# A change to a kernel

A Trainium2 kernel in Tile for eight cores. Each change is traced through the code before it is run; then its result is given, and at the end why.

## The reference

~~~python
import math
import jax, jax.numpy as jnp
from jax import lax
import numpy as np
D_MODEL = 1024
BATCH = 1
SEQ = 2048
DEPTH = 1
MIX_WIDTH = D_MODEL
CONV_WIDTH = MIX_WIDTH // 2
SSM_WIDTH = MIX_WIDTH - CONV_WIDTH
CONV_KERNEL = 31
SSM_GROUP = 16
SSM_GROUPS = SSM_WIDTH // SSM_GROUP
SSM_STATE = 64
IN_COLS = 2 * CONV_WIDTH + SSM_WIDTH
FFN_HIDDEN = ((8 * D_MODEL + 3 * 256 - 1) // (3 * 256)) * 256
DT_MIN = 1e-3
DT_MAX = 1e-1
NORM_EPS = 1e-6
kernel_name = "hybrid_conformer_s5_parallel_encoder"
def rms_norm(x, g):
    xf = x.astype(jnp.float32)
    y = xf * lax.rsqrt(jnp.mean(xf * xf, axis=-1, keepdims=True) + NORM_EPS)
    return (y * g.astype(jnp.float32)).astype(x.dtype)
def layer_norm(x, g, b):
    xf = x.astype(jnp.float32)
    mu = jnp.mean(xf, axis=-1, keepdims=True)
    var = jnp.mean(jnp.square(xf - mu), axis=-1, keepdims=True)
    y = (xf - mu) * lax.rsqrt(var + NORM_EPS)
    return (y * g.astype(jnp.float32) + b.astype(jnp.float32)).astype(x.dtype)
def depthwise_conv(h, w, b):
    c = h.shape[-1]
    y = lax.conv_general_dilated(
        h, w[:, None, :].astype(h.dtype), window_strides=(1,),
        padding=[(CONV_KERNEL // 2, CONV_KERNEL // 2)],
        dimension_numbers=("NWC", "WIO", "NWC"), feature_group_count=c)
    return y + b.astype(h.dtype)
def _linear_combine(e1, e2):
    a1, b1 = e1
    a2, b2 = e2
    return a2 * a1, a2 * b1 + b2
def s5_direction(u_c, a_re, a_im, log_dt, b_re, b_im, c_re, c_im, reverse):
    f32 = jnp.float32
    lam = lax.complex(a_re.astype(f32), a_im.astype(f32))
    dt = jnp.exp(log_dt.astype(f32))[:, None]
    a_bar = jnp.exp(lam * dt)
    b_bar = ((a_bar - 1.0) / lam)[:, :, None] * lax.complex(b_re.astype(f32), b_im.astype(f32))
    bu = jnp.einsum("blgh,gph->blgp", u_c, b_bar)
    a_seq = jnp.broadcast_to(a_bar, (1, u_c.shape[1]) + a_bar.shape)
    _, states = lax.associative_scan(_linear_combine, (a_seq, bu), reverse=reverse, axis=1)
    c_mat = lax.complex(c_re.astype(f32), c_im.astype(f32))
    return jnp.real(jnp.einsum("blgp,ghp->blgh", states, c_mat))
def s5_mixer(u, a_re, a_im, log_dt, b_re, b_im, c_re, c_im, d_skip, glu_w, glu_b):
    bsz, length, _ = u.shape
    uf = u.astype(jnp.float32).reshape(bsz, length, SSM_GROUPS, SSM_GROUP)
    u_c = uf.astype(jnp.complex64)
    y_fwd = s5_direction(u_c, a_re[0], a_im[0], log_dt[0], b_re[0], b_im[0], c_re[0], c_im[0], False)
    y_bwd = s5_direction(u_c, a_re[1], a_im[1], log_dt[1], b_re[1], b_im[1], c_re[1], c_im[1], True)
    y = (y_fwd + y_bwd).reshape(bsz, length, SSM_WIDTH) + d_skip.astype(jnp.float32) * uf.reshape(bsz, length, SSM_WIDTH)
    z = jax.nn.gelu(y)
    z = z * jax.nn.sigmoid(z @ glu_w.astype(jnp.float32) + glu_b.astype(jnp.float32))
    return z.astype(u.dtype)
def setup_float32(seed: int = 0) -> dict:
    key = jax.random.key(0)
    ks = jax.random.split(key, 24)
    f32 = jnp.float32
    L2 = (DEPTH, 2)
    def nrm(k, shape, scale):
        return jax.random.normal(k, shape, f32) * scale
    def gain(k, shape):
        return 1.0 + 0.05 * jax.random.normal(k, shape, f32)
    n_idx = jnp.arange(SSM_STATE, dtype=f32)
    a_im_base = jnp.broadcast_to(math.pi * n_idx, L2 + (SSM_GROUPS, SSM_STATE))
    return {
        "x": jax.random.normal(ks[0], (BATCH, SEQ, D_MODEL), f32),
        "mix_norm_pre": gain(ks[1], (DEPTH, D_MODEL)),
        "mix_norm_post": gain(ks[2], (DEPTH, D_MODEL)),
        "w_in": nrm(ks[3], (DEPTH, D_MODEL, IN_COLS), D_MODEL ** -0.5),
        "conv_dw_w": nrm(ks[4], (DEPTH, CONV_KERNEL, CONV_WIDTH), CONV_KERNEL ** -0.5),
        "conv_dw_b": nrm(ks[5], (DEPTH, CONV_WIDTH), 0.02),
        "conv_ln_g": gain(ks[6], (DEPTH, CONV_WIDTH)),
        "conv_ln_b": nrm(ks[7], (DEPTH, CONV_WIDTH), 0.02),
        "ssm_a_re": -0.5 + 0.01 * jax.random.normal(ks[8], L2 + (SSM_GROUPS, SSM_STATE), f32),
        "ssm_a_im": a_im_base + 0.01 * jax.random.normal(ks[9], L2 + (SSM_GROUPS, SSM_STATE), f32),
        "ssm_log_dt": jax.random.uniform(ks[10], L2 + (SSM_GROUPS,), f32, math.log(DT_MIN), math.log(DT_MAX)),
        "ssm_b_re": nrm(ks[11], L2 + (SSM_GROUPS, SSM_STATE, SSM_GROUP), (2 * SSM_GROUP) ** -0.5),
        "ssm_b_im": nrm(ks[12], L2 + (SSM_GROUPS, SSM_STATE, SSM_GROUP), (2 * SSM_GROUP) ** -0.5),
        "ssm_c_re": nrm(ks[13], L2 + (SSM_GROUPS, SSM_GROUP, SSM_STATE), (2 * SSM_STATE) ** -0.5),
        "ssm_c_im": nrm(ks[14], L2 + (SSM_GROUPS, SSM_GROUP, SSM_STATE), (2 * SSM_STATE) ** -0.5),
        "ssm_d": nrm(ks[15], (DEPTH, SSM_WIDTH), 1.0),
        "ssm_glu_w": nrm(ks[16], (DEPTH, SSM_WIDTH, SSM_WIDTH), SSM_WIDTH ** -0.5),
        "ssm_glu_b": nrm(ks[17], (DEPTH, SSM_WIDTH), 0.02),
        "w_out": nrm(ks[18], (DEPTH, MIX_WIDTH, D_MODEL), MIX_WIDTH ** -0.5),
        "ffn_norm_pre": gain(ks[19], (DEPTH, D_MODEL)),
        "ffn_norm_post": gain(ks[20], (DEPTH, D_MODEL)),
        "ffn_w_gate": nrm(ks[21], (DEPTH, D_MODEL, FFN_HIDDEN), D_MODEL ** -0.5),
        "ffn_w_up": nrm(ks[22], (DEPTH, D_MODEL, FFN_HIDDEN), D_MODEL ** -0.5),
        "ffn_w_down": nrm(ks[23], (DEPTH, FFN_HIDDEN, D_MODEL), FFN_HIDDEN ** -0.5),
    }
def reference_float32(x, mix_norm_pre, mix_norm_post, w_in, conv_dw_w, conv_dw_b, conv_ln_g, conv_ln_b,
              ssm_a_re, ssm_a_im, ssm_log_dt, ssm_b_re, ssm_b_im, ssm_c_re, ssm_c_im, ssm_d,
              ssm_glu_w, ssm_glu_b, w_out, ffn_norm_pre, ffn_norm_post, ffn_w_gate, ffn_w_up,
              ffn_w_down):
    for layer in range(DEPTH):
        h = rms_norm(x, mix_norm_pre[layer])
        proj = h @ w_in[layer]
        conv_val = proj[..., :CONV_WIDTH]
        conv_gate = proj[..., CONV_WIDTH:2 * CONV_WIDTH]
        u = proj[..., 2 * CONV_WIDTH:]
        c = conv_val * jax.nn.sigmoid(conv_gate)
        c = depthwise_conv(c, conv_dw_w[layer], conv_dw_b[layer])
        c = jax.nn.silu(layer_norm(c, conv_ln_g[layer], conv_ln_b[layer]))
        s = s5_mixer(u, ssm_a_re[layer], ssm_a_im[layer], ssm_log_dt[layer], ssm_b_re[layer],
                     ssm_b_im[layer], ssm_c_re[layer], ssm_c_im[layer], ssm_d[layer],
                     ssm_glu_w[layer], ssm_glu_b[layer])
        mixed = jnp.concatenate([c, s.astype(c.dtype)], axis=-1) @ w_out[layer]
        x = x + rms_norm(mixed, mix_norm_post[layer])
        h = rms_norm(x, ffn_norm_pre[layer])
        f = (jax.nn.silu(h @ ffn_w_gate[layer]) * (h @ ffn_w_up[layer])) @ ffn_w_down[layer]
        x = x + rms_norm(f, ffn_norm_post[layer])
    return x
_drawn_inputs = setup_float32
def setup_float32(seed=0):
    import zlib
    import numpy as np
    out = dict(_drawn_inputs(seed))
    spreads = {}
    factors = {'conv_ln_b': 4.017,
     'ssm_a_re': 200.0,
     'ssm_glu_b': 8.0,
     'ssm_a_im': 34.608,
     'ssm_log_dt': 37.296,
     'ssm_b_re': 48.248,
     'ssm_b_im': 48.28,
     'ssm_c_re': 47.488,
     'ssm_c_im': 48.432}
    for name, (base, spread) in spreads.items():
        noise = np.random.default_rng([zlib.crc32(name.encode()), seed]).standard_normal(out[name].shape)
        drawn = base * np.exp(spread * noise) if base else spread * noise
        out[name] = __import__('jax').numpy.asarray(drawn.astype(out[name].dtype))
    for name, factor in factors.items():
        out[name] = (out[name] * factor).astype(out[name].dtype)
    return out
def setup_inputs():
    return {k: jnp.asarray(v).astype(jnp.bfloat16) for k, v in setup_float32(0).items()}
def reference(**inputs):
    out = reference_float32(**{k: v.astype(jnp.float32) for k, v in inputs.items()})
    return jax.tree.map(lambda v: v.astype(jnp.bfloat16), out)
~~~

## The kernel

This version passes the check below. Parts that the changes do not touch are left out, as marked.

~~~python
import contextlib
import numpy as np
import ml_dtypes
import concourse.bass as bass
import concourse.tile as tile
from concourse import mybir
from concourse.libnrt import PhysicalAddress, get_dma_mask_from_physical, logical_to_physical_core_id
F32 = mybir.dt.float32
BF16 = mybir.dt.bfloat16
ALU = mybir.AluOpType
ACTF = mybir.ActivationFunctionType
NB = 2
T = 8 * NB
NC = 2048 // T
NK = T + 1 + NC
EPS = 1e-6
TWO_PI = 2.0 * np.pi
SIN_SCALE = 6.283185
MAGIC = 1.5 * 2.0 ** 23
def input_shard_spec():
    s8 = ("core_a", "core_b", "hbm")
    return {
        "conv_dw_w": (None, None, s8),
        "conv_dw_b": (None, s8),
    }
def kernel(tc, ins, outs):
    nc = tc.nc
    out = outs[0]
    PE, DVE, ACT, POOL = nc.tensor, nc.vector, nc.scalar, nc.gpsimd
    groups = [list(range(8))]
    ident_np = np.eye(128, dtype=np.float32)
    mask16_np = np.zeros((128, 16), np.float32)
    mask16_np[np.arange(128), np.arange(128) % 16] = 1.0
    shift_np = np.zeros((128, 352), np.float32)
    shift_np[np.arange(128), np.arange(128) + 112] = 1.0
    kk_np = np.tile(np.concatenate([np.arange(T + 1), T * np.arange(NC)]).astype(np.float32)[None], (128, 1))
    consts_np = np.concatenate([ident_np, mask16_np, shift_np, kk_np], axis=1).astype(ml_dtypes.bfloat16)
    NCON = consts_np.shape[1]
    consts_d = nc.inline_tensor(consts_np, name="consts_d")
    sync_dep = mybir.DependencyInfo(mybir.DependencyClass.Sync, mybir.DependencyReason.SCHED_ONLY)
    def after(load, inst):
        tc.add_manual_dep(load.ins, inst.ins.name, sync_dep, reason="keeps the DMA engines free for a send")
    with tc.sbuf_pool(name="sb", bufs=1) as sb, \
# ... lines 44 to 47 left out
        ea = early_stack.enter_context(tc.sbuf_pool(name="ea", bufs=1))
        def bank(dt=F32, cols=512):
            return psp.tile([128, cols], dt, name="ps", tag="ps")
        def slow(eng, out_, in_):
            return eng.dma_start(out=out_, in_=in_, allow_slow_non_contiguous=True)
        def chan_vec(name, n, behind=None):
            t_ = sb.tile([128, n], BF16, name="v_" + name)
            ld = slow(nc.sync, t_[:], ins[name][0].rearrange("(k p) -> p k", p=128))
            if behind is not None:
                after(ld, behind)
            return t_
        def chan_load(name, pat, behind):
            t_ = sb.tile([128, 4], BF16, name="v_" + name)
            after(slow(nc.sync, t_[:], ins[name][0].rearrange(pat, c=4)), behind)
            return t_
        QO, QN = 16, 56
        T0 = ea.tile([16, QN + 8, 4], BF16, name="T0")
        POOL.memset(T0[:], 0.0)
        pid = nc.sync.partition_id()
        mine = bass.ds(pid, 1)
        pid_g = POOL.partition_id()
        mine_g = bass.ds(pid_g, 1)
        consts = sb.tile([128, NCON], BF16, name="consts")
        nc.scalar.dma_start(out=consts[:], in_=consts_d[:])
        ident = consts[:, 0:128]
        mask16 = consts[:, 128:144]
        shift = consts[:, 144:496]
        kk = consts[:, 496:496 + NK]
        slow(nc.scalar, T0[:, QO:QO + 31, :], ins["conv_dw_w"][0].rearrange("k (h c) -> h k c", c=4))
        ACT.preload_act_table_set("exp_and_others")
        X = sb.tile([128, 2, 1024], BF16, name="X")
        xv = ins["x"][0].rearrange("(t n r) d -> r n t d", t=2, n=128, r=8)
        for t in range(2):
            nc.sync.dma_start(out=X[:, t, :], in_=xv[mine, :, t, :].rearrange("o n d -> (o n) d"))
        winv = ins["w_in"][0].rearrange("(k p) c -> p k c", p=128)
        win = {}
        def win_load(sec):
            win[sec] = ea.tile([128, 8, 512], BF16, name=f"win{sec}")
            for h in range(2 if sec else 1):
                ks = slice(4 * h, 4 * h + 4) if sec else slice(0, 8)
                nc.sync.dma_start(out=win[sec][:, ks], in_=winv[:, ks, sec:sec + 512])
        win_u = [ea.tile([128, 4, 512], BF16, name=f"win_u{i}") for i in range(2)]
        def win_u_load(i):
            nc.sync.dma_start(out=win_u[i][:], in_=winv[:, 4 * i:4 * i + 4, 1024:1536])
        a_raw = sb.tile([128, 2, 4], BF16, name="a_raw")
        ldt = sb.tile([128, 4], BF16, name="ldt")
        Bt = ea.tile([128, 2, 4, 16], BF16, name="Bt")
        Crow = ea.tile([128, 2, 64], BF16, name="Crow")
# ... lines 96 to 106 left out
        half_pi = sb.tile([128, 1], F32, name="half_pi")
        POOL.memset(half_pi[:], float(np.pi / 2))
        mhalf = sb.tile([128, 2], F32, name="mhalf")
        POOL.memset(mhalf[:], -0.5)
        ones = sb.tile([128, 128], BF16, name="ones")
# ... lines 112 to 121 left out
        dc0 = sb.tile([16, 4], BF16, name="dc0")
        slow(nc.sync, dc0[:], dv[mine].rearrange("o h c -> (o h) c"))
        win_load(0)
        junk = sb.tile([128, 1024], BF16, name="junk")
        def rstd_of(ss, parts, eps, name):
            r = wk.tile([128, 1], F32, name="rs_" + name)
            m = wk.tile([128, 1], F32, name="rm_" + name)
            if parts == 2:
                DVE.scalar_tensor_tensor(out=m[:], in0=ss[:, 0:1], scalar=eps, in1=ss[:, 1:2],
                                         op0=ALU.add, op1=ALU.add)
            else:
                DVE.tensor_scalar(out=m[:], in0=ss[:, 0:1], scalar1=eps, scalar2=None, op0=ALU.add)
            POOL.tensor_tensor(out=r[:], in0=m[:], in1=mhalf[:, 0:1], op=ALU.pow)
            return r
        def square_sum(src, ss, i, j=0):
            ACT.activation(out=junk[:, j:j + src.shape[-1]], in_=src, func=ACTF.Square, scale=1.0 / 32,
                           accum_out=ss[:, i:i + 1])
        def diagonal(r):
            d = wk.tile([128, 128], BF16, name="dgx")
            DVE.tensor_scalar(out=d[:], in0=ident, scalar1=r[:, 0:1], scalar2=None, op0=ALU.mult)
            return d
        def transposed(xs, d):
            pt = (bank(), bank())
            for k in range(8):
                PE.matmul(pt[k // 4][:, k % 4 * 128:(k % 4 + 1) * 128], lhsT=xs[:, k * 128:(k + 1) * 128], rhs=d[:],
                          start=True, stop=True)
            return pt
        def evacuate_v(pt, dst, t, g):
            DVE.tensor_tensor(out=dst[:, 0:4, t * 128:(t + 1) * 128],
                              in0=pt[0][:, 0:512].rearrange("p (k n) -> p k n", k=4),
                              in1=g[:, 0:4].unsqueeze(2).to_broadcast([128, 4, 128]), op=ALU.mult)
        def evacuate_a(pt, dst, t, gf):
            for k in range(4, 8):
                ACT.activation(out=dst[:, k, t * 128:(t + 1) * 128], in_=pt[1][:, (k - 4) * 128:(k - 3) * 128],
                               func=ACTF.Copy, scale=gf[:, k:k + 1])
        def evacuate(pt, dst, t, g, gf):
            evacuate_v(pt, dst, t, g)
            evacuate_a(pt, dst, t, gf)
        def warm(n):
            wb = bank()
            for _ in range(n):
                PE.matmul(wb[:], lhsT=ident, rhs=consts[:, 0:512], start=True, stop=True)
        tqp = bank()
        for s in range(8):
            PE.matmul(tqp[:, 0:4 * QN], lhsT=shift[0:16, 112 - 16 * s:240 - 16 * s], rhs=T0[:, s:s + QN, :].rearrange("p q c -> p (q c)"),
                      start=(s == 0), stop=(s == 7))
        Tq = ea.tile([128, QN, 4], BF16, name="Tq")
        gpre_f = sb.tile([128, 8], F32, name="gpre_f")
        hT = ea.tile([128, 8, 256], BF16, name="hT")
        sqs = [sb.tile([128, 2], F32, name=f"sqx{t}") for t in range(2)]
        npar = [0]
        def par(n=4, nm=None):
            npar[0] += 1
            return sb.tile([128, n], F32, name=nm or f"par{npar[0]}")
        def tt(o, a, b, op, eng=DVE):
            eng.tensor_tensor(out=o, in0=a, in1=b, op=op)
        def ts(o, a, s1, s2, o0, o1=None, eng=DVE):
            if o1 is None:
                eng.tensor_scalar(out=o, in0=a, scalar1=s1, scalar2=None, op0=o0)
            else:
                eng.tensor_scalar(out=o, in0=a, scalar1=s1, scalar2=s2, op0=o0, op1=o1)
        are, aim = a_raw[:, 0, :], a_raw[:, 1, :]
        xr, th, trn, rnd, fr, afr, sh, ch, lm, tmp, den = (par() for _ in range(11))
        mag = ea.tile([128, 4, T + 1], F32, name="mag")
        ang = ea.tile([128, 4, NK], F32, name="ang")
        angr = ea.tile([128, 4, NK], F32, name="angr")
        absa = ea.tile([128, 4, NK], F32, name="absa")
        Sn = ea.tile([128, 4, T + 1], F32, name="Sn")
        Cs = ea.tile([128, 4, T + 1], F32, name="Cs")
        Cb = ea.tile([128, 4, NC], BF16, name="Cb")
        S2 = ea.tile([128, 4, 2, NC], BF16, name="S2")
# ... lines 193 to 196 left out
        dt_ = sb.tile([128, 4], F32, name="dt_")
        rst = []
        junk_v = sb.tile([128, 512], BF16, name="junk_v")
        dgs, pts = [], []
        for t in range(2):
# ... lines 202 to 204 left out
            rst.append(rstd_of(sqs[t], 2, EPS, "n"))
        ACT.activation(out=dt_[:], in_=ldt[:], func=ACTF.Exp)
        ACT.copy(out=Tq[:].rearrange("p q c -> p (q c)"), in_=tqp[:, 0:4 * QN])
        warm(3)
# ... lines 209 to 211 left out
        tt(mag[:], kb(0, T + 1), pb(xr, T + 1), ALU.mult)
        ACT.activation(out=th[:], in_=xr[:], func=ACTF.Tanh, scale=0.5)
        ACT.activation(out=mag[:], in_=mag[:], func=ACTF.Exp)
        ACT.preload_act_table_set("silu_and_others")
# ... lines 216 to 233 left out
        uT = ea.tile([128, 4, 256], BF16, name="uT")
        cT = ea.tile([128, 4, 256], BF16, name="cT")
        U = ea.tile([128, 4, 256], BF16, name="U")
        Cc = ea.tile([128, 4, 256], BF16, name="Cc")
        ZS = ea.tile([128, 4, 256], BF16, name="ZS")
        CS = ea.tile([128, 4, 256], BF16, name="CS")
        Zr = ea.tile([128, 4, 256], BF16, name="Zr")
        Cr = ea.tile([128, 4, 256], BF16, name="Cr")
        A2A = "R (S h) c n -> S (R h) c n"
        def win_cols(k, sec, ct):
            if sec == 1024:
                return win_u[k // 4][:, k % 4, ct * 128:(ct + 1) * 128]
            return win[sec][:, k, :].rearrange("p (q c) -> p c q", c=4)[:, ct]
        with tc.collective(replica_groups=groups, shared_outs=[U[:], Cc[:], Zr[:], Cr[:]], sems=4) as cc:
            s_u, s_c, s_z, s_k = cc.sems
            def exchange(dst, src, sem):
                inc = cc.remote_dma_broadcast_einops(dst[:], src[:], remote_sem=sem, rearrange=A2A, sizes={"h": 16})
                cc.wait_inc(sem, inc, acquire=[dst[:]])
                return cc.last_trigger
            XS = ea.tile([128, 4, 2, NC + 2], BF16, name="XS")
            POOL.memset(XS[:, :, :, 0:1], 0.0)
            POOL.memset(XS[:, :, :, NC + 1:NC + 2], 0.0)
            CM = ea.tile([128, 4, 5, 8, 16], BF16, name="CM")
            def conv_matrix(ct):
                w_ = Tq[:, QO - 8:QO + 32, ct].rearrange("p (d t) -> p d t", t=8)[:, :, ::-1]
                POOL.tensor_tensor(out=CM[:, ct], in0=w_.unsqueeze(3).to_broadcast([128, 5, 8, 16]),
                                   in1=mask16.unsqueeze(1).unsqueeze(1).to_broadcast([128, 5, 8, 16]), op=ALU.mult)
            tt(ang[:, :, K2], kb(T + 1, NK), pb(fr, NC), ALU.mult, POOL)
            ts(angr[:, :, K2], ang[:, :, K2], MAGIC, -MAGIC, ALU.add, ALU.add, POOL)
            ACT.activation(out=sh[:], in_=fr[:], func=ACTF.Sin, scale=SIN_SCALE / 2)
            ACT.activation(out=ch[:], in_=afr[:], func=ACTF.Sin, scale=-SIN_SCALE / 2, bias=half_pi[:])
            evacuate_a(pts[0], hT, 0, gpre_f)
            ACT.activation(out=Sn[:], in_=ang[:, :, K1], func=ACTF.Sin, scale=SIN_SCALE)
            ACT.activation(out=Cs[:], in_=absa[:, :, K1], func=ACTF.Sin, scale=-SIN_SCALE, bias=half_pi[:])
            evacuate_a(pts[1], hT, 1, gpre_f)
            Pr = ea.tile([128, 4, T + 1], F32, name="Pr")
            Pi = ea.tile([128, 4, T + 1], F32, name="Pi")
            E1, q1, q2, w1, w2 = par(), par(), par(), par(8), par(8)
            cq2 = sb.tile([128, 2, 4], F32, name="cq2")
# ... lines 273 to 292 left out
            PrE = ea.tile([128, 4, T + 1, 16], BF16, name="PrE")
            PiE = ea.tile([128, 4, T + 1, 16], BF16, name="PiE")
            bq = ea.tile([128, 4, 2, 2, 16], BF16, name="bq")
            bt = [ea.tile([128, 2, 4, 16], F32, name=f"bt{i}") for i in range(2)]
# ... lines 297 to 301 left out
            DVE.scalar_tensor_tensor(out=bq[:, :, 1, 0], in0=bt[1][:, 0], scalar=-1.0, in1=bt[1][:, 1], op0=ALU.mult, op1=ALU.subtract)
            def spread(d, P_, E_, copy):
                copy(out=E_[:, 2 * d:2 * d + 2], in_=P_[:, 2 * d:2 * d + 2].unsqueeze(3).to_broadcast([128, 2, T + 1, 16]))
            S5 = [128, 2, 2, T, 16]
            def product(o_, d, x, E_, q, w_, sel, eng=DVE):
                tt(o_[:, x], E_[:, 2 * d + x, sel].unsqueeze(1).to_broadcast([128, 2, T, 16]),
                   q[:, 2 * d + x, w_].unsqueeze(2).to_broadcast([128, 2, T, 16]), ALU.mult, eng)
# ... lines 309 to 312 left out
            tB1 = ea.tile(S5, BF16, name="tB1")
            product(tB1, 1, 0, PiE, bq, 1, slice(0, T), POOL)
            up_ = [bank() for _ in range(4)]
            def u_part(ct, ks, ts_=slice(0, 256)):
                for k in ks:
                    PE.matmul(up_[ct][:, ts_], lhsT=win_cols(k, 1024, ct), rhs=hT[:, k, ts_],
                              start=(k == 0 and ts_.start == 0), stop=(k == 7), skip_group_check=True)
# ... lines 320 to 330 left out
            gluw = ea.tile([128, 4, 512], BF16, name="gluw")
            wout = ea.tile([128, 8, 1024], BF16, name="wout")
            gpost = sb.tile([128, 1024], BF16, name="gpost")
            ld = nc.sync.dma_start(out=gluw[:], in_=ins["ssm_glu_w"][0].rearrange("(c q) j -> q c j", c=4))
            after(ld, t_u)
            ld = nc.sync.dma_start(out=wout[:, 0:4, :], in_=ins["w_out"][0, 0:512].rearrange("(q c) j -> q c j", c=4))
            after(ld, t_u)
            gf_pre = chan_vec("ffn_norm_pre", 8, t_u)
            cln_g, cln_b = chan_load("conv_ln_g", "(q c) -> q c", t_u), chan_load("conv_ln_b", "(q c) -> q c", t_u)
            glu_b = chan_load("ssm_glu_b", "(c q) -> q c", t_u)
            cbias = sb.tile([128, 4], BF16, name="cbias")
            after(slow(nc.sync, cbias[:],
                       ins["conv_dw_b"][0].rearrange("(h c) -> h c", c=4).unsqueeze(0).to_broadcast([8, 16, 4])), t_u)
            ld = nc.sync.dma_start(out=wout[:, 4:8, :], in_=ins["w_out"][0, 512:1024].rearrange("(c q) j -> q c j", c=4))
            after(ld, t_u)
            wgv = ins["ffn_w_gate"][0].rearrange("(k p) c -> p k c", p=128)
            wuv = ins["ffn_w_up"][0].rearrange("(k p) c -> p k c", p=128)
            wdv = ins["ffn_w_down"][0].rearrange("(k p) c -> p k c", p=128)
            HC = (5, 5, 6, 6)
            wgc, wuc = [None] * 4, [None] * 4
            def ffn_tiles(i, pool):
                c0, c1 = sum(HC[:i]) * 128, sum(HC[:i + 1]) * 128
                wgc[i] = pool.tile([128, 8, c1 - c0], BF16, name=f"wg{i}", tag=f"wg{i}")
                wuc[i] = pool.tile([128, 8, c1 - c0], BF16, name=f"wu{i}", tag=f"wu{i}")
            def ffn_load(i, which, ks=slice(0, 8), behind=None):
                c0, c1 = sum(HC[:i]) * 128, sum(HC[:i + 1]) * 128
                w_, v_ = (wgc, wgv) if which == 0 else (wuc, wuv)
                ld = nc.sync.dma_start(out=w_[i][:, ks], in_=v_[:, ks, c0:c1])
                if behind is not None:
                    after(ld, behind)
            GT, OT = ([ea.tile([128, 2, 2, T, 16], BF16, name=f"{nm}{d}") for d in range(2)] for nm in ("GT", "OT"))
            def table(dst, d, q, sel, op, eng=DVE, tB=None):
                tA = wk.tile(S5, BF16, name="tA")
                made = tB is not None
                tB = tB if made else wk.tile(S5, BF16, name="tB")
                for x in range(2):
                    product(tA, d, x, PrE, q, 0, sel, eng)
                    if not made:
                        product(tB, d, x, PiE, q, 1, sel, eng)
                tt(dst[d][:], tA[:], tB[:], op, eng)
            rev = slice(T - 1, None, -1)
            rr = ea.tile([128, 2, 2, 2, NC], F32, name="rr")
            G = [ea.tile([128, 2, NB, 128], BF16, name=f"G{x}") for x in range(4)]
            def g_part(x):
                p = bank(BF16, 2 * NB * 128)
                for ri in range(2):
                    for i in range(NB):
                        o = (ri * NB + i) * 128
                        PE.transpose(p[:, o:o + 128], GT[x // 2][:, x % 2, ri, 8 * i:8 * i + 8, :].rearrange("p k h -> p (k h)"), ident)
                ACT.copy(out=G[x][:].rearrange("p a b c -> p (a b c)"), in_=p[:])
            table(GT, 0, bq, rev, ALU.add)
            ACT.activation(out=S2[:, :, 0, :], in_=ang[:, :, K2], func=ACTF.Sin, scale=SIN_SCALE)
            table(GT, 1, bq, slice(0, T), ALU.add, tB=tB1)
            gp = [bank() for _ in range(4)]
            def gate(ct, j, sec, ks=range(8)):
                for k in ks:
                    PE.matmul(gp[ct][:, j * 256:(j + 1) * 256], lhsT=win_cols(k, sec, ct), rhs=hT[:, k, :],
                              start=(k == 0), stop=(k == 7))
            tgs = [None] * 4
            def gate_tanh(ct):
                tg = ea.tile([128, 256], F32, name=f"tg{ct}")
                ACT.activation(out=tg[:], in_=gp[ct][:, 0:256], func=ACTF.Tanh, scale=0.5)
                tgs[ct] = tg
            gate(0, 0, 512, range(4))
# ... lines 395 to 404 left out
            cq = ea.tile([128, 4, 2, 2, 16], BF16, name="cq")
# ... lines 406 to 411 left out
            Dd = ea.tile([16, 4, 16], BF16, name="Dd")
# ... lines 413 to 422 left out
            for cp in range(2):
                POOL.tensor_copy(out=rr[:, cp].rearrange("p d r m -> p d (r m)"),
                                 in_=mag[:, cp::2, T:T + 1].to_broadcast([128, 2, 2 * NC]))
            POOL.memset(rr[:, :, :, :, 0:1], 0.0)
            table(OT, 1, cq, slice(T, 0, -1), ALU.subtract, POOL)
            for ct in range(4):
                conv_matrix(ct)
            Uv = U[:].rearrange("p c (m i) -> p c i m", i=NB)
            Vs = ea.tile([128, 2, 2, 2, NC], BF16, name="Vs")
# ... lines 432 to 446 left out
            Vm = ea.tile([128, 2, 2, 2, NC], BF16, name="Vm")
            Vt = ea.tile([128, 2, 2, 2, NC], BF16, name="Vt")
            zz = ea.tile([128, 2, 2, 2, NC], BF16, name="zz")
# ... lines 450 to 453 left out
            def demodulate(cp):
                tt(Vm[:, cp], Vs[:, cp], coef[cp][0], ALU.mult)
                tt(Vt[:, cp], Vs[:, cp, :, ::-1, :], coef[cp][1], ALU.mult)
                tt(Vm[:, cp], Vm[:, cp], Vt[:, cp], ALU.add)
            def scan(cp):
                DVE.tensor_tensor_scan(out=fl(zz[:, cp]), data0=fl(rr[:, cp]), data1=fl(Vm[:, cp]), initial=0.0,
                                       op0=ALU.mult, op1=ALU.add)
            def modulate(cp):
                tt(Vm[:, cp], zz[:, cp], coef[cp][0], ALU.mult)
                tt(Vt[:, cp], zz[:, cp, :, ::-1, :], coef[cp][1], ALU.mult)
                tt(XS[:, cp, :, 1:NC + 1], Vm[:, cp, 0], Vt[:, cp, 0], ALU.subtract)
                tt(XS[:, 2 + cp, :, NC:0:-1], Vm[:, cp, 1], Vt[:, cp, 1], ALU.subtract)
            lngf = sb.tile([128, 2, 4], F32, name="lngf")
            POOL.tensor_copy(out=lngf[:, 0], in_=cln_g[:])
            POOL.tensor_copy(out=lngf[:, 1], in_=cln_b[:])
            gbh = sb.tile([128, 4], F32, name="gbh")
            ts(gbh[:], glu_b[:], 0.5, None, ALU.mult, eng=POOL)
            gfpre_f = sb.tile([128, 8], F32, name="gfpre_f")
            POOL.tensor_copy(out=gfpre_f[:], in_=gf_pre[:])
            def value(ct):
                gate(ct, 1, 0)
            def gated(ct):
                DVE.scalar_tensor_tensor(out=cT[:, ct, :], in0=tgs[ct][:], scalar=1.0, in1=gp[ct][:, 256:512],
                                         op0=ALU.add, op1=ALU.mult)
# ... lines 478 to 507 left out
            KL = ea.tile([128, 2, 64], BF16, name="KL")
# ... lines 509 to 523 left out
            M = ea.tile([128, 4, 2 * NB - 1, 128], BF16, name="M")
# ... lines 525 to 539 left out
            t_c = exchange(Cc, cT, s_c)
# ... lines 541 to 552 left out
            for cp in range(2):
# ... lines 554 to 564 left out
                for c2 in range(2):
                    ct = 2 * cp + c2
                    ACT.activation(out=ZS[:, ct, :], in_=yp[ct][:, 0:256], func=ACTF.Gelu_apprx_tanh)
            t_z = exchange(Zr, ZS, s_z)
            for ct in range(4):
                p = bank()
                for n_, di in enumerate((2, 0, 1, 3, 4)):
                    d = di - 2
                    lo, hi = max(0, -d), 256 - max(0, d)
                    PE.matmul(p[:, lo:hi], lhsT=CM[:, ct, di].rearrange("p t h -> p (t h)"),
                              rhs=Cc[:, ct, lo + d:hi + d], start=(n_ == 0), stop=(n_ == 4))
                ACT.activation(out=CS[:, ct, :], in_=p[:, 0:256], func=ACTF.Identity, scale=0.5, bias=cbias[:, ct:ct + 1])
            t_k = exchange(Cr, CS, s_k)
            ffn_load(0, 0, behind=t_k)
            ld = nc.sync.dma_start(out=gpost[:], in_=ins["mix_norm_post"][0:1, :].to_broadcast([128, 1024]))
            after(ld, t_k)
            ffn_load(0, 1, slice(4, 8), t_k)
            ffn_load(0, 1, slice(0, 4), t_k)
            gfpp = {}
            for n in (64, 32):
                q = 128 // n
                gfpp[n] = sb.tile([128, 1024 // q], BF16, name=f"gfpp{n}")
# ... lines 587 to 592 left out
            xc = ea.tile([128, 4, 256], BF16, name="xc", tag="uT")
            sq = ea.tile([128, 4, 256], BF16, name="sq", tag="cT")
            Zh = ea.tile([128, 4, 256], BF16, name="Zh", tag="Vt")
            ts(Zh[:], Zr[:], 0.5, None, ALU.mult)
            mixs = ea.tile([128, 4, 256], BF16, name="mixs", tag="Cc")
            mixc = ea.tile([128, 4, 256], BF16, name="mixc", tag="U")
            def glu(jt):
                p = bank()
                for ct in range(4):
                    PE.matmul(p[:, 0:256], lhsT=gluw[:, ct, jt * 128:(jt + 1) * 128],
                              rhs=Zr[:, ct, :], start=(ct == 0), stop=(ct == 3))
                gth = ea.tile([128, 256], BF16, name=f"gth{jt}", tag=f"tg{jt}")
                ACT.activation(out=gth[:], in_=p[:, 0:256], func=ACTF.Tanh, scale=0.5, bias=gbh[:, jt:jt + 1])
                return gth
            def glu_mul(jt, gth):
                DVE.scalar_tensor_tensor(out=mixs[:, jt, :], in0=gth[:], scalar=1.0, in1=Zh[:, jt, :],
                                         op0=ALU.add, op1=ALU.mult)
            mo = [[bank() for _ in range(2)] for _ in range(2)]
            def wout_part(t, k0, k1, hfs=range(2)):
                for hf, k in [(hf, k) for hf in hfs for k in range(k0, k1)]:
                    mx = mixs if k < 4 else mixc
                    PE.matmul(mo[t][hf][:], lhsT=mx[:, k % 4, t * 128:(t + 1) * 128],
                              rhs=wout[:, (k + 4) % 8, hf * 512:(hf + 1) * 512], start=(k == 0), stop=(k == 7))
            mups, vaps, lrps, vrs = ([None] * 2 for _ in range(4))
            tok = [slice(0, 128), slice(128, 256)]
            def mean(t):
                mups[t] = bank()
                for ct in range(4):
                    PE.matmul(mups[t][:, 0:128], lhsT=ones[:], rhs=Cr[:, ct, tok[t]], start=(ct == 0), stop=(ct == 3))
            def centre(t):
                mu = wk.tile([128, 128], BF16, name="mu")
                DVE.tensor_copy(out=mu[:], in_=mups[t][:, 0:128])
                tt(xc[:, :, tok[t]], Cr[:, :, tok[t]], mu[:].unsqueeze(1).to_broadcast([128, 4, 128]), ALU.subtract)
            def squares(t):
                tt(sq[:, :, tok[t]], xc[:, :, tok[t]], xc[:, :, tok[t]], ALU.mult)
            def variance(t):
                vaps[t] = bank()
                for ct in range(4):
                    PE.matmul(vaps[t][:, 0:1], lhsT=sq[:, ct, tok[t]], rhs=ones[:, 0:1], start=(ct == 0), stop=(ct == 3))
                va = wk.tile([128, 1], F32, name="va")
                vrs[t] = wk.tile([128, 1], BF16, name="vr")
                ts(va[:], vaps[t][:, 0:1], EPS, None, ALU.add)
                POOL.tensor_tensor(out=vrs[t][:], in0=va[:], in1=mhalf[:, 0:1], op=ALU.pow)
# ... lines 636 to 649 left out
            def columns_x():
                pt = bank()
                for k in range(4, 8):
                    PE.matmul(pt[:, (k - 4) * 128:(k - 3) * 128], lhsT=X[:, 0, k * 128:(k + 1) * 128],
                              rhs=ident, start=(k == 4), stop=False, skip_group_check=True)
                return pt
            def columns_m(pt):
                d = diagonal(r1[0])
                for k in range(4, 8):
                    PE.matmul(pt[:, (k - 4) * 128:(k - 3) * 128], lhsT=gpb[0][:, k * 128:(k + 1) * 128],
                              rhs=d[:], start=False, stop=(k == 7), skip_group_check=True)
            def half_residual(t, hf):
                DVE.scalar_tensor_tensor(out=X1[:, t, HS[hf]], in0=gpb[t][:, HS[hf]], scalar=r1[t][:, 0:1],
                                         in1=X[:, t, HS[hf]], op0=ALU.mult, op1=ALU.add)
            def columns(t, ks):
                pt = bank(BF16, 1024)
                for k in ks:
                    PE.transpose(pt[:, k % 4 * 128:(k % 4 + 1) * 128], X1[:, t, k * 128:(k + 1) * 128], ident)
                return pt
            def gained(t):
                for hf in range(2):
                    square_sum(mo[t][hf][:], sums[t][0], hf, hf * 512)
                DVE.tensor_tensor(out=gpb[t][:, HS[0]], in0=mo[t][0][:], in1=gpost[:, HS[0]], op=ALU.mult)
                r1[t] = rstd_of(sums[t][0], 2, EPS, "p")
                DVE.tensor_tensor(out=gpb[t][:, HS[1]], in0=mo[t][1][:], in1=gpost[:, HS[1]], op=ALU.mult)
# ... lines 675 to 699 left out
            HS = [slice(0, 512), slice(512, 1024)]
            sums = [[wk.tile([128, 2], F32, name=nm) for nm in ("pss", "ssn")] for t in range(2)]
            X1 = sb.tile([128, 2, 1024], BF16, name="X1")
            gpb = [sb.tile([128, 1024], BF16, name=f"gpb{t}") for t in range(2)]
# ... lines 704 to 715 left out
        wd = la.tile([128, 22, 1024], BF16, name="wd")
        for i in range(2):
            nc.sync.dma_start(out=wd[:, i * 11:(i + 1) * 11, :], in_=wdv[:, i * 11:(i + 1) * 11, :])
        NS = 5
        hid = la.tile([128, 22, 256], BF16, name="hid")
        hps = {}
        def up_gate(ht, ns):
            p = hps.setdefault(ht, None) or bank()
            hps[ht] = p
            ci = next(i for i in range(4) if ht < sum(HC[:i + 1]))
            ho = ht - sum(HC[:ci])
            for j, w_ in enumerate((wgc[ci], wuc[ci])):
                for k in range(8):
                    PE.matmul(p[:, j * 256 + ns.start:j * 256 + ns.stop], lhsT=w_[:, k, ho * 128:(ho + 1) * 128],
                              rhs=h2T[:, k, ns], start=(k == 0), stop=(k == 7))
        def hidden(ht):
            p = hps[ht]
            sg = wk.tile([128, 256], F32, name="sg")
            DVE.tensor_tensor(out=sg[:], in0=p[:, 0:256], in1=R2[:], op=ALU.mult)
            ACT.activation(out=sg[:], in_=sg[:], func=ACTF.Silu)
            DVE.tensor_tensor(out=hid[:, ht, :], in0=sg[:], in1=p[:, 256:512], op=ALU.mult)
        h2T = la.tile([128, 8, 256], BF16, name="h2T")
        def residual_squares(t):
            for hf in range(2):
                square_sum(X1[:, t, HS[hf]], sums[t][1], hf, hf * 512)
# ... lines 741 to 747 left out
        def up_gate_k(ht, k):
            for jj, w_ in enumerate((wgc[0], wuc[0])):
                PE.matmul(hps[ht][:, jj * 256:jj * 256 + 128], lhsT=w_[:, k, ht * 128:(ht + 1) * 128],
                          rhs=h2T[:, k, 0:128], start=(k == 4 and jj == 0), stop=(k == 3), skip_group_check=True)
# ... lines 752 to 764 left out
        ones_1 = la.tile([128, 128], BF16, name="ones_1")
        POOL.memset(ones_1[:], 1.0)
        R2 = la.tile([128, 256], F32, name="R2")
        dg = [[la.tile([128, 128], BF16, name=f"dg{t}{i}") for i in range(2)] for t in range(2)]
        r2c = la.tile([128, 2], F32, name="r2c")
# ... lines 770 to 775 left out
        def row_scales():
            rb = bank()
            for t in range(2):
                for i in range(2):
                    PE.matmul(rb[:, t * 128:(t + 1) * 128], lhsT=ones_1[:], rhs=dg[t][i][:], start=(i == 0), stop=(i == 1))
            ACT.copy(out=R2[:], in_=rb[:, 0:256])
# ... lines 782 to 790 left out
        eps_t = sb.tile([128, 1], F32, name="eps_t")
        POOL.memset(eps_t[:], EPS)
        pairs = {}
        for n in (64, 32):
            q = 128 // n
            pairs[n] = sb.tile([128, 128], BF16, name=f"pairs{n}")
# ... lines 797 to 801 left out
        pairs_f = sb.tile([128, 128], F32, name="pairs_f")
        POOL.tensor_copy(out=pairs_f[:], in_=pairs[32][:])
        pieces = [(0, 64), (64, 64), (128, 64), (192, 32), (224, 32)]
        NP = len(pieces)
        X1p = [la.tile([128, 8 * n], BF16, name=f"X1p{b}") for b, (_, n) in enumerate(pieces)]
        r2p = la.tile([128, NP], F32, name="r2p")
# ... lines 808 to 813 left out
        r2q = la.tile([128, NP], F32, name="r2q")
        POOL.tensor_tensor(out=r2q[:], in0=r2p[:], in1=r2p[:], op=ALU.mult)
        finp = [la.tile([128, 8 * n], BF16, name=f"finp{b}") for b, (_, n) in enumerate(pieces)]
        everyp = [sb.tile([128, 8, 8 * n] if b + 1 < NP else [128, 2, 1024], BF16, name=f"everyp{b}", tag=("wg0", "wu0", "wg1", "wu1", "everyp4")[b])
                  for b, (_, n) in enumerate(pieces)]
        with tc.collective(replica_groups=groups, shared_outs=[e_[:] for e_ in everyp], sems=2 * NP) as cc:
            def to_root(dst, src, sems, rows=None):
                for arm in tc.SwitchCoreId([mybir.EngineType.Pool], n=128):
                    rank = arm.logical % 8
# ... lines 823 to 834 left out
                    if rank == 0:
                        for i in range(2):
                            cc.wait_inc(sems[i], len(moves) * sum(m_.bit_count() for m_ in masks[4 * i:4 * i + 4]),
                                        acquire=[dst[:, 4 * i:4 * i + 4, :] if rows is None else dst[:, i, :]])
            def down(b, ks):
                t0, n = pieces[b]
                for k in ks:
                    for c in range(128 // n):
                        PE.matmul(fps[b][c * n:(c + 1) * n, 0:8 * n], lhsT=hid[:, k, t0:t0 + n],
                                  rhs=wd[:, k, c * 8 * n:(c + 1) * 8 * n], start=(k == 0), stop=(k == 21),
                                  tile_position=(0, c * n))
# ... lines 846 to 864 left out
            for b, (t0, n) in enumerate(pieces):
                fp = fps[b][:, 0:8 * n]
                ssp = wk.tile([128, 1], F32, name="ssp")
                square_sum(fp, ssp, 0)
                halves = [ssp]
                if b + 1 < NP:
                    halves = [wk.tile([128, 1], BF16, name=f"half{i}") for i in range(2)]
# ... lines 872 to 879 left out
                rmp = wk.tile([128, 1], F32, name="rmp")
                rp = wk.tile([128, 1], F32, name="rp")
                ACT.activation(out=rmp[:], in_=sp_[:, 0:1], func=ACTF.Sqrt, scale=r2q[:, b:b + 1], bias=eps_t[:])
                tpp = la.tile([128, 512], F32, name="tpp", bufs=2)
# ... lines 884 to 896 left out
~~~

## The check

Each version is built for the chip and then run in the instruction-level simulator with its race detector on. The run must end, and the outputs must be finite and agree with the reference within bounds. A version can fail by a data race, a semaphore race, a deadlock, NaN or inf, wrong values, a read of memory that it has not written, or a refusal by the build. The simulator fills memory that was never written with NaN and refuses most reads of bytes that still belong to an earlier tile. Tile gives a tile its slot at its first write; tiles of one tag take their slots in the order in which the code first writes them, while other ready work may be reordered; a deadlock over slots is found when the kernel is built.

## Change 1, to the kernel above

~~~diff
--- before.py
+++ after.py
@@ -29,12 +29,12 @@
     PE, DVE, ACT, POOL = nc.tensor, nc.vector, nc.scalar, nc.gpsimd
     groups = [list(range(8))]
     ident_np = np.eye(128, dtype=np.float32)
-    mask16_np = np.zeros((128, 16), np.float32)
-    mask16_np[np.arange(128), np.arange(128) % 16] = 1.0
+    mask8_np = np.zeros((128, 8), np.float32)
+    mask8_np[np.arange(128), np.arange(128) % 8] = 1.0
     shift_np = np.zeros((128, 352), np.float32)
     shift_np[np.arange(128), np.arange(128) + 112] = 1.0
     kk_np = np.tile(np.concatenate([np.arange(T + 1), T * np.arange(NC)]).astype(np.float32)[None], (128, 1))
-    consts_np = np.concatenate([ident_np, mask16_np, shift_np, kk_np], axis=1).astype(ml_dtypes.bfloat16)
+    consts_np = np.concatenate([ident_np, mask8_np, shift_np, kk_np], axis=1).astype(ml_dtypes.bfloat16)
     NCON = consts_np.shape[1]
     consts_d = nc.inline_tensor(consts_np, name="consts_d")
     sync_dep = mybir.DependencyInfo(mybir.DependencyClass.Sync, mybir.DependencyReason.SCHED_ONLY)
@@ -60,8 +60,8 @@
             t_ = sb.tile([128, 4], BF16, name="v_" + name)
             after(slow(nc.sync, t_[:], ins[name][0].rearrange(pat, c=4)), behind)
             return t_
-        QO, QN = 16, 56
-        T0 = ea.tile([16, QN + 8, 4], BF16, name="T0")
+        QO, QN = 16, 48
+        T0 = ea.tile([16, QN + 15, 8], BF16, name="T0")
         POOL.memset(T0[:], 0.0)
         pid = nc.sync.partition_id()
         mine = bass.ds(pid, 1)
@@ -70,10 +70,11 @@
         consts = sb.tile([128, NCON], BF16, name="consts")
         nc.scalar.dma_start(out=consts[:], in_=consts_d[:])
         ident = consts[:, 0:128]
-        mask16 = consts[:, 128:144]
-        shift = consts[:, 144:496]
-        kk = consts[:, 496:496 + NK]
-        slow(nc.scalar, T0[:, QO:QO + 31, :], ins["conv_dw_w"][0].rearrange("k (h c) -> h k c", c=4))
+        mask8 = consts[:, 128:136]
+        shift = consts[:, 136:488]
+        kk = consts[:, 488:488 + NK]
+        for j in range(2):
+            slow(nc.scalar, T0[8 * j:8 * j + 8, QO - j:QO - j + 31, :], ins["conv_dw_w"][0].rearrange("k (h e) -> h k e", e=8))
         ACT.preload_act_table_set("exp_and_others")
         X = sb.tile([128, 2, 1024], BF16, name="X")
         xv = ins["x"][0].rearrange("(t n r) d -> r n t d", t=2, n=128, r=8)
@@ -163,9 +164,10 @@
                 PE.matmul(wb[:], lhsT=ident, rhs=consts[:, 0:512], start=True, stop=True)
         tqp = bank()
         for s in range(8):
-            PE.matmul(tqp[:, 0:4 * QN], lhsT=shift[0:16, 112 - 16 * s:240 - 16 * s], rhs=T0[:, s:s + QN, :].rearrange("p q c -> p (q c)"),
+            PE.matmul(tqp[:, 0:8 * QN], lhsT=shift[0:16, 112 - 16 * s:240 - 16 * s],
+                      rhs=T0[:, 2 * s:2 * s + QN, :].rearrange("p q e -> p (q e)"),
                       start=(s == 0), stop=(s == 7))
-        Tq = ea.tile([128, QN, 4], BF16, name="Tq")
+        Tq = ea.tile([128, QN, 8], BF16, name="Tq")
         gpre_f = sb.tile([128, 8], F32, name="gpre_f")
         hT = ea.tile([128, 8, 256], BF16, name="hT")
         sqs = [sb.tile([128, 2], F32, name=f"sqx{t}") for t in range(2)]
@@ -204,8 +206,8 @@
                                      op0=ALU.mult, op1=ALU.mult, accum_out=sqs[t][:, 1:2])
             rst.append(rstd_of(sqs[t], 2, EPS, "n"))
         ACT.activation(out=dt_[:], in_=ldt[:], func=ACTF.Exp)
-        ACT.copy(out=Tq[:].rearrange("p q c -> p (q c)"), in_=tqp[:, 0:4 * QN])
-        warm(3)
+        ACT.copy(out=Tq[:].rearrange("p q e -> p (q e)"), in_=tqp[:, 0:8 * QN])
+        warm(1)
         dgs.append(diagonal(rst[0]))
         tt(xr[:], are, dt_[:], ALU.mult)
         tt(trn[:], aim, dt_[:], ALU.mult)
@@ -243,9 +245,16 @@
         def win_cols(k, sec, ct):
             if sec == 1024:
                 return win_u[k // 4][:, k % 4, ct * 128:(ct + 1) * 128]
-            return win[sec][:, k, :].rearrange("p (q c) -> p c q", c=4)[:, ct]
+            return win[sec][:, k, :].rearrange("p (q e) -> p e q", e=8)[:, ct]
         with tc.collective(replica_groups=groups, shared_outs=[U[:], Cc[:], Zr[:], Cr[:]], sems=4) as cc:
             s_u, s_c, s_z, s_k = cc.sems
+            def exchange_halves(dst, src, sem):
+                inc = 0
+                for b in range(2):
+                    r_ = slice(b * 64, b * 64 + 64)
+                    inc += cc.remote_dma_broadcast_einops(dst[r_], src[r_], remote_sem=sem, rearrange=A2A, sizes={"h": 8})
+                cc.wait_inc(sem, inc, acquire=[dst[:]])
+                return cc.last_trigger
             def exchange(dst, src, sem):
                 inc = cc.remote_dma_broadcast_einops(dst[:], src[:], remote_sem=sem, rearrange=A2A, sizes={"h": 16})
                 cc.wait_inc(sem, inc, acquire=[dst[:]])
@@ -253,11 +262,11 @@
             XS = ea.tile([128, 4, 2, NC + 2], BF16, name="XS")
             POOL.memset(XS[:, :, :, 0:1], 0.0)
             POOL.memset(XS[:, :, :, NC + 1:NC + 2], 0.0)
-            CM = ea.tile([128, 4, 5, 8, 16], BF16, name="CM")
-            def conv_matrix(ct):
-                w_ = Tq[:, QO - 8:QO + 32, ct].rearrange("p (d t) -> p d t", t=8)[:, :, ::-1]
-                POOL.tensor_tensor(out=CM[:, ct], in0=w_.unsqueeze(3).to_broadcast([128, 5, 8, 16]),
-                                   in1=mask16.unsqueeze(1).unsqueeze(1).to_broadcast([128, 5, 8, 16]), op=ALU.mult)
+            CM = ea.tile([128, 8, 3, 16, 8], BF16, name="CM")
+            def conv_matrix(e):
+                w_ = Tq[:, :, e].rearrange("p (d t) -> p d t", t=16)[:, :, ::-1]
+                POOL.tensor_tensor(out=CM[:, e], in0=w_.unsqueeze(3).to_broadcast([128, 3, 16, 8]),
+                                   in1=mask8.unsqueeze(1).unsqueeze(1).to_broadcast([128, 3, 16, 8]), op=ALU.mult)
             tt(ang[:, :, K2], kb(T + 1, NK), pb(fr, NC), ALU.mult, POOL)
             ts(angr[:, :, K2], ang[:, :, K2], MAGIC, -MAGIC, ALU.add, ALU.add, POOL)
             ACT.activation(out=sh[:], in_=fr[:], func=ACTF.Sin, scale=SIN_SCALE / 2)
@@ -333,14 +342,22 @@
             gpost = sb.tile([128, 1024], BF16, name="gpost")
             ld = nc.sync.dma_start(out=gluw[:], in_=ins["ssm_glu_w"][0].rearrange("(c q) j -> q c j", c=4))
             after(ld, t_u)
-            ld = nc.sync.dma_start(out=wout[:, 0:4, :], in_=ins["w_out"][0, 0:512].rearrange("(q c) j -> q c j", c=4))
-            after(ld, t_u)
+            for a in range(2):
+                ld = nc.sync.dma_start(out=wout[a * 64:a * 64 + 64, 0:4, :],
+                                       in_=ins["w_out"][0, 0:512].rearrange("(q a c) j -> a q c j", a=2, c=4)[a])
+                after(ld, t_u)
             gf_pre = chan_vec("ffn_norm_pre", 8, t_u)
-            cln_g, cln_b = chan_load("conv_ln_g", "(q c) -> q c", t_u), chan_load("conv_ln_b", "(q c) -> q c", t_u)
+            def conv_vec(name):
+                t_ = sb.tile([128, 4], BF16, name="v_" + name)
+                for a in range(2):
+                    after(slow(nc.sync, t_[a * 64:a * 64 + 64], ins[name][0].rearrange("(q a c) -> a q c", a=2, c=4)[a]), t_u)
+                return t_
+            cln_g, cln_b = conv_vec("conv_ln_g"), conv_vec("conv_ln_b")
             glu_b = chan_load("ssm_glu_b", "(c q) -> q c", t_u)
             cbias = sb.tile([128, 4], BF16, name="cbias")
-            after(slow(nc.sync, cbias[:],
-                       ins["conv_dw_b"][0].rearrange("(h c) -> h c", c=4).unsqueeze(0).to_broadcast([8, 16, 4])), t_u)
+            for a in range(2):
+                after(slow(nc.sync, cbias[a * 64:a * 64 + 64], ins["conv_dw_b"][0].rearrange("(h a c) -> a h c", a=2, c=4)[a]
+                           .unsqueeze(0).to_broadcast([8, 8, 4])), t_u)
             ld = nc.sync.dma_start(out=wout[:, 4:8, :], in_=ins["w_out"][0, 512:1024].rearrange("(c q) j -> q c j", c=4))
             after(ld, t_u)
             wgv = ins["ffn_w_gate"][0].rearrange("(k p) c -> p k c", p=128)
@@ -384,8 +401,12 @@
             gp = [bank() for _ in range(4)]
             def gate(ct, j, sec, ks=range(8)):
                 for k in ks:
-                    PE.matmul(gp[ct][:, j * 256:(j + 1) * 256], lhsT=win_cols(k, sec, ct), rhs=hT[:, k, :],
-                              start=(k == 0), stop=(k == 7))
+                    for a in range(2):
+                        o = j * 256 + a * 128
+                        for b in range(2):
+                            PE.matmul(gp[ct][b * 64:b * 64 + 64, o:o + 128], lhsT=win_cols(k, sec, 4 * a + ct),
+                                      rhs=hT[:, k, b::2], start=(k == 0), stop=(k == 7), tile_position=(0, b * 64),
+                                      skip_group_check=True)
             tgs = [None] * 4
             def gate_tanh(ct):
                 tg = ea.tile([128, 256], F32, name=f"tg{ct}")
@@ -426,7 +447,8 @@
             POOL.memset(rr[:, :, :, :, 0:1], 0.0)
             table(OT, 1, cq, slice(T, 0, -1), ALU.subtract, POOL)
             for ct in range(4):
-                conv_matrix(ct)
+                for a in range(2):
+                    conv_matrix(4 * a + ct)
             Uv = U[:].rearrange("p c (m i) -> p c i m", i=NB)
             Vs = ea.tile([128, 2, 2, 2, NC], BF16, name="Vs")
             for cp in range(2):
@@ -537,7 +559,7 @@
             gate(3, 1, 0, range(4, 8))
             modulate(0)
             gated(3)
-            t_c = exchange(Cc, cT, s_c)
+            t_c = exchange_halves(Cc, cT, s_c)
             ffn_tiles(0, sb)
             ffn_tiles(1, sb)
             modulate(1)
@@ -568,13 +590,17 @@
             t_z = exchange(Zr, ZS, s_z)
             for ct in range(4):
                 p = bank()
-                for n_, di in enumerate((2, 0, 1, 3, 4)):
-                    d = di - 2
-                    lo, hi = max(0, -d), 256 - max(0, d)
-                    PE.matmul(p[:, lo:hi], lhsT=CM[:, ct, di].rearrange("p t h -> p (t h)"),
-                              rhs=Cc[:, ct, lo + d:hi + d], start=(n_ == 0), stop=(n_ == 4))
-                ACT.activation(out=CS[:, ct, :], in_=p[:, 0:256], func=ACTF.Identity, scale=0.5, bias=cbias[:, ct:ct + 1])
-            t_k = exchange(Cr, CS, s_k)
+                for b in range(2):
+                    for n_, d in enumerate((0, -1, 1)):
+                        lo, hi = max(0, -d), 128 - max(0, d)
+                        for a in range(2):
+                            PE.matmul(p[a * 64:a * 64 + 64, b * 128 + lo:b * 128 + hi],
+                                      lhsT=CM[:, 4 * a + ct, d + 1, 8 * b:8 * b + 8, :].rearrange("p t h -> p (t h)"),
+                                      rhs=Cc[:, ct, a * 128 + lo + d:a * 128 + hi + d], start=(n_ == 0), stop=(n_ == 2),
+                                      tile_position=(0, a * 64), skip_group_check=True)
+                ACT.activation(out=CS[:, ct, :].rearrange("p (m b) -> p b m", b=2),
+                               in_=p[:, 0:256].rearrange("p (b m) -> p b m", b=2), func=ACTF.Identity, scale=0.5, bias=cbias[:, ct:ct + 1])
+            t_k = exchange_halves(Cr, CS, s_k)
             ffn_load(0, 0, behind=t_k)
             ld = nc.sync.dma_start(out=gpost[:], in_=ins["mix_norm_post"][0:1, :].to_broadcast([128, 1024]))
             after(ld, t_k)
~~~

### Trace

1. Hunks in the diff's order.
 - `mask16` becomes `mask8`; consts lose 8 columns, so `shift` and `kk` move to 136 and 488.
 - `QN` 56 to 48; `T0` becomes [16, 63, 8], loaded by two DMAs on the ACT queue.
 - The `tqp` matmuls write 384 columns; `Tq` is [128, 48, 8]; `warm(3)` becomes `warm(1)`.
 - `win_cols` deals conv columns by e=8.
 - `exchange_halves` is new: two remote sends on one semaphore.
 - `CM` becomes [128, 8, 3, 16, 8] and `conv_matrix(e)` is called 8 times.
 - `wout[:, 0:4]`, `cln_g`, `cln_b` and `cbias` load as two partition halves.
 - `gate` becomes four matmuls per k into bank `gp[ct]`.
 - `t_c` and `t_k` use `exchange_halves`.
 - The convolution writes two partition halves and two column halves of `p`; the ACT evacuation interleaves columns.

2. Constants. 128+8 = 136, 136+352 = 488, and NK = 16+1+128 = 145, so NCON = 633. `warm` reads columns 0:512, inside. The slices agree with the concatenation.

3. Does `T0` hold the taps where `Tq` needs them? Partition 8j+h, index 16-j+k holds tap k of channel 8h+e. The last written index is 46 and the last read is 2·7+47 = 61, below 63; `POOL.memset(T0[:], 0.0)` fills the rest. Matmul s copies partition p to 16s+p, so partition 8·tau+h (tau = 2s+j) holds tap q+tau-16. For s=0, j=0, q=16 that is tap 0; for s=7, j=1, q=0 it is tap -1, index 14 of `T0`, a zero since j=1 starts at 15. The 384 fp32 columns take 1536 bytes of a 2048-byte bank. All of `Tq` is copied.

4. Is `CM` the right Toeplitz matrix? `Tq[:, :, e]` split as (d t), reversed in t, gives tap 16d+15-t'+tau-16 = 16d+tau-t'-1. With block shift d-1, the offset of input from output is 16(d-1)+tau-t', and adding 15 for the centre gives the same tap. The mask keeps equal h. Correct; Pool touches only SBUF here.

5. Layout through the first exchange. Core r holds local token l as global 8l+r. `hT[:, k, b::2]` takes l = 2m+b, global 16m+8b+r. The output lands at partition 64b+q, column a·128+m, with channel 8q+4a+ct. `A2A` with h=8 on 64 partitions sends q = 8S+h to core S, partition 64b+8R+h = 8·tau+h with tau = 8b+R. That matches `CM`'s contraction index. Both sends fill all 128 partitions of `dst`, and `inc` adds both counts before one full `wait_inc`, so no partial total is relied on.

6. Convolution accumulation in `p`. For b=0 the order is d=0 for a=0 then a=1, both with `start`, then -1 and +1. The a halves are partitions 0-63 and 64-127, different quadrants. Does b=1's `start` harm b=0? It clears the bits of b=0's columns, but that group already ended with n_=2, and data is untouched. For d=-1, lo=1, hi=128, reading a·128+0 to a·128+126; for d=+1, it reads a·128+1 to a·128+127. Neither crosses into the other a half. Sound.

7. Return path. `CS` receives column 2m+b from b·128+m, the local token order. Its partition 64a+8t+h goes to core t; on arrival, partition 64a+8R+h is channel 8(8R+h)+4a+c. `wout` with "(q a c)" and `conv_vec` index exactly that. `cbias` repeats [8, 4] for 8 t per half, channel 8h+4a+c. Consistent.

8. `gate` accumulation. The lines are `for k in ks: for a in range(2): ... for b in range(2): PE.matmul(gp[ct][b * 64:b * 64 + 64, o:o + 128], ... start=(k == 0)`. For j=0 the first trip, k=0, issues:
 - a=0, b=0: partitions 0-63, columns 0:128, start.
 - a=0, b=1: partitions 64-127, columns 0:128, start.
 - a=1, b=0: partitions 0-63, columns 128:256, start.
 - a=1, b=1: partitions 64-127, columns 128:256, start.
 Does the third start touch the first group? The Trainium skill's PSUM page states that a `first_mm` matmul clears the written bits over the whole 2 KiB bank on the quadrants it writes, whichever columns it writes. All 512 fp32 columns of `gp[ct]` are one bank. So the third matmul clears the bits of columns 0:128 on partitions 0-63, and the fourth does so on 64-127. Their data remains.

9. Next trip, k=1: a=0 has `start` false, and its bits are clear, so it overwrites the k=0 product. It then sets bits, and k=2 to k=7 add. The a=1 columns had no later start, so they accumulate all eight. At k=7, columns 0:128 hold k=1..7 only. The PSUM page says such a second group's start makes the first overwrite its partial sum, with no error raised.

10. Could another line repair it? `skip_group_check=True` only silences a check of groups. The other users avoid this form: `u_part` has `start=(k == 0 and ts_.start == 0)` and `columns_x` has `start=(k == 4)` for a shared bank. The old `gate` had one group per j and finished it before the next start in that order. A split such as `range(4)` then `range(4, 8)` keeps k=0 in the first part, so the loss remains. PE writes land in issue order.

11. Size of the error. Both j=0 (gate) and j=1 (value) lose the first 128 of 1024 contraction terms, for a=0, that is channels e=0..3 of every 8, half the convolution channels, on all tokens. That is roughly a third of each pre-activation's rms. It passes through the sigmoid product, convolution and layer norm into `mixed`, which is normalised and added to x. The values remain finite.

12. Legality nearby. M=64 at tile position (0, 64b) matches output partitions starting at 0 or 64. The column tiles share the full row tile and use disjoint quadrants. The moving operand's step of 2 is an SBUF read; no page refuses it. `CM` grows by 1024 bytes, `T0` by 496 and `Tq` by 320, small; the total cannot be formed from the printed lines.

13. Weighing: layouts, halos and the exchange check out. The certain fault is the interleaved `start` in `gate`, independent of schedule, and silent until outputs are compared. The forecast is finite but wrong values.

Verdict before the run: it gives wrong values (chance of passing: 6 in 100).

### Result

The version gave wrong values.

~~~text
AssertionError: relative error 1.933812e-01 > 2e-2
assert 0.19338121007990736 < 0.02
~~~

## Why change 1 failed

Another version passed the same check. Against the failing version:

~~~diff
--- before.py
+++ after.py
@@ -405,7 +405,7 @@
                         o = j * 256 + a * 128
                         for b in range(2):
                             PE.matmul(gp[ct][b * 64:b * 64 + 64, o:o + 128], lhsT=win_cols(k, sec, 4 * a + ct),
-                                      rhs=hT[:, k, b::2], start=(k == 0), stop=(k == 7), tile_position=(0, b * 64),
+                                      rhs=hT[:, k, b::2], start=(k == 0 and a == 0), stop=(k == 7), tile_position=(0, b * 64),
                                       skip_group_check=True)
             tgs = [None] * 4
             def gate_tanh(ct):
~~~

The cause is in `gate`. For each k it runs `for a in range(2)`, then `for b in range(2)`, with `start=(k == 0)`. At k=0, j=0, b=0 the a=0 matmul starts columns 0:128 on partitions 0-63. The a=1 matmul then starts columns 128:256 on the same partitions of the same bank, `gp[ct]`. b=1 does the same on partitions 64-127.

The rule is on the Trainium skill's PSUM page: a matmul with `first_mm` clears the has_written bits of the whole 2 KiB bank on the quadrants it writes, and leaves the data. So at k=1 the a=0 matmul finds clear bits and overwrites the k=0 product. It ends with k=1..7, 896 of 1024 terms. This hits gate and value (j=1) in half the convolution channels. The message gives only a relative error of 0.193 and names no instruction, but the version that passes differs in this one `start` alone, which ties the error to it.

The repair, `start=(k == 0 and a == 0)`, leaves one clearing per j in each partition half, and a=1 first overwrites where bits are clear. That cures it; `skip_group_check=True` stays in both versions. The earlier kernel used the same `start=(k == 0)` safely, because one matmul group covered all 256 columns of a j.

A chip would be harmed too: that page measured this on trn2, with no error raised. This kernel was not run there.

The trace in hindsight. The forecast was right. Step 8 decided it, by listing the four k=0 matmuls and applying the bank-wide clear; step 9 carried it to k=1..7 and step 11 to half the channels. The recounts hold: 128 of 1024 terms is about 0.35 of the rms, `T0` grows by 1008-512 = 496 bytes, `Tq` by 768-448 = 320, `CM` by 6144-5120 = 1024.

Step 10's order of the old groups rests partly on left-out calls of `gate`. Step 12 left the space total and the stepped `hT[:, k, b::2]` open. The passing version keeps both, together with the exchanges and the convolution, so the check accepts them; on a chip they are not run. No second fault was named.

To carry over. When a change splits one matmul group into several column groups of one PSUM bank and interleaves them over k, list the first trip's matmuls per bank and quadrant: a later start there makes the earlier group's next matmul overwrite its partial sum.
